# A change to a kernel

A Trainium2 kernel in raw Bass. Each change is traced through the code before it is run; then its result is given, and at the end why.

## The inputs

From the reference program:

~~~python
D_MODEL = 1024
BATCH = 1
SEQ = 256
DEPTH = 2
CHUNK = 64
WINDOW = 128
WINDOW_CHUNKS = WINDOW // CHUNK
EPS = 1e-6
NEG_INF = -1e30
N_Q_HEADS = 8
N_KV_HEADS = 2
HEAD_DIM = 64
ATTN_WIDTH = N_Q_HEADS * HEAD_DIM
KV_WIDTH = N_KV_HEADS * HEAD_DIM
GLA_HEADS = 4
GLA_WIDTH = D_MODEL - ATTN_WIDTH
GLA_HEAD_V = GLA_WIDTH // GLA_HEADS
GLA_KEY_WIDTH = GLA_WIDTH // 2
GLA_HEAD_K = GLA_KEY_WIDTH // GLA_HEADS
GATE_RANK = 16
GATE_TAU = 16.0
D_FF = 2816
IN_COLS = ATTN_WIDTH + 2 * KV_WIDTH + 2 * GLA_KEY_WIDTH + GLA_WIDTH + GATE_RANK + GLA_WIDTH
kernel_name = "hymba_swa_sink_gla_macaron"
_drawn_inputs = setup_inputs
def setup_inputs(seed: int = 0) -> dict:
    key = jax.random.key(seed)
    ks = jax.random.split(key, 24)
    nrm = lambda k, shape, scale: jax.random.normal(k, shape, jnp.float32) * scale
    gain = lambda k, shape: 1.0 + 0.02 * jax.random.normal(k, shape, jnp.float32)
    L, D, F = DEPTH, D_MODEL, D_FF
    return {
        "x": jax.random.normal(ks[0], (BATCH, SEQ, D), jnp.float32),
        "ffn1_norm": gain(ks[1], (L, D)),
        "ffn1_w_gate": nrm(ks[2], (L, D, F), D ** -0.5),
        "ffn1_w_up": nrm(ks[3], (L, D, F), D ** -0.5),
        "ffn1_w_down": nrm(ks[4], (L, F, D), F ** -0.5),
        "mix_norm": gain(ks[5], (L, D)),
        "w_in": nrm(ks[6], (L, D, IN_COLS), D ** -0.5),
        "attn_sinks": nrm(ks[7], (L, N_Q_HEADS), 0.5),
        "attn_out_norm": gain(ks[8], (L, ATTN_WIDTH)),
        "gla_gate_up": nrm(ks[9], (L, GATE_RANK, GLA_KEY_WIDTH), GATE_RANK ** -0.5),
        "gla_gate_bias": nrm(ks[10], (L, GLA_KEY_WIDTH), 0.1),
        "gla_out_norm": gain(ks[11], (L, GLA_HEAD_V)),
        "w_out": nrm(ks[12], (L, D, D), D ** -0.5),
        "ffn2_norm": gain(ks[13], (L, D)),
        "ffn2_w_gate": nrm(ks[14], (L, D, F), D ** -0.5),
        "ffn2_w_up": nrm(ks[15], (L, D, F), D ** -0.5),
        "ffn2_w_down": nrm(ks[16], (L, F, D), F ** -0.5),
        "final_norm": gain(ks[17], (D,)),
    }
def setup_inputs(seed=0):
    import zlib
    import numpy as np
    out = dict(_drawn_inputs(seed))
    spreads = {}
    factors = {'ffn1_norm': 3.634,
     'attn_out_norm': 13.384,
     'gla_gate_bias': 2.728,
     'gla_out_norm': 20.429,
     'ffn2_norm': 6.114,
     'final_norm': 8.248,
     'attn_sinks': 4.845}
    for name, (base, spread) in spreads.items():
        noise = np.random.default_rng([zlib.crc32(name.encode()), seed]).standard_normal(out[name].shape)
        drawn = base * np.exp(spread * noise) if base else spread * noise
        out[name] = __import__('jax').numpy.asarray(drawn.astype(out[name].dtype))
    for name, factor in factors.items():
        out[name] = (out[name] * factor).astype(out[name].dtype)
    return out
~~~

## The kernel

This version passes the check below. Parts that the changes do not touch are left out, as marked.

~~~python
from contextlib import ExitStack
import concourse.bass as bass
from concourse import mybir
F32 = mybir.dt.float32
F32R = mybir.dt.float32r
I32 = mybir.dt.int32
ALU = mybir.AluOpType
ACT = mybir.ActivationFunctionType
AX = mybir.AxisListType
P = 128
SEQ = 256
D = 1024
DEPTH = 2
KT = D // P
TT = SEQ // P
FF = 2816
UC = 256
GROUPS = FF // UC
FT = UC // P
# ... lines 20 to 22 left out
HD = 64
# ... lines 24 to 27 left out
EPS = 1e-6
SLOT = KT * UC
WIDE = UC + RANK
# ... lines 31 to 43 left out
MU = 15
LU = 2 * FU + MU
# ... lines 46 to 52 stand in the diff
(M_KV, M_V1, M_Q0, M_Q1, M_QG, M_KG, M_V0, M_R0, M_R1, M_WO) = range(10)
PAIRED = [M_Q0, M_Q1, M_WO, M_WO + 1, M_WO + 2]
BLOCKS = ((1, 64, 192), (0, 256, 128))
# ... lines 56 to 62 stand in the diff
def trunk(nc, xt, par_d, gain0_d, cst_d, fg, fu, fd, w_in, w_out, out):
    ctx = ExitStack()
    with ctx:
        def sb(name, shape, dt=F32):
            return ctx.enter_context(nc.sbuf_tensor(name, shape, dt))
        def sem(name):
            return ctx.enter_context(nc.semaphore(name))
        raw = sb("raw", [P, 3, KT * WIDE])
        whi = sb("whi", [P, 3, KT * WIDE], F32R)
# ... lines 72 to 78 stand in the diff
        sq = sb("sq", [P, KT, SEQ])
        sqsum = sb("sqsum", [P, SEQ])
        sqsum_a = sb("sqsum_a", [P, SEQ])
        par = sb("par", [P, NPAR])
        gain0 = sb("gain0", [P, KT])
# ... lines 84 to 87 left out
        rs_a = sb("rs_a", [P, 8])
        rs_y = sb("rs_y", [P, 8])
        rcol = sb("rcol", [P, TT])
        rB = sb("rB", [P, SEQ])
        work = sb("work", [P, 4 * FT, SEQ])
# ... lines 93 to 96 left out
        hhi = [h_parts[:, i] for i in range(2)]
        hlo = [h_parts[:, 2 + i] for i in range(2)]
# ... lines 99 to 115 left out
        S = sb("S", [P, HEADS, 3 * P])
# ... lines 117 to 130 left out
        mixhi = [at_parts[:, 0, k, :] for k in range(4)] + [xhi[:, k, :] for k in range(4, KT)]
        mixlo = [at_parts[:, 1, k, :] for k in range(4)] + [xlo[:, k, :] for k in range(4, KT)]
        ps = [ctx.enter_context(nc.psum_tensor(f"ps{i}", [P, 512], F32)) for i in range(8)]
        acc = [ps[4 + i][:, :].rearrange("p (m t) -> p m t", m=2) for i in range(4)]
        def tiles(bank):
            return ps[bank][:, :].rearrange("p (m t) -> p m t", m=2)
        def split_views(slot, width, halves):
            r, h, lo = raw[:, slot, 0:width], whi[:, slot, 0:width], wlo[:, slot, 0:width]
            if halves:
                r = r.rearrange("p (h n c) -> p h n c", h=2, c=HD)
                h, lo = (w.rearrange("p (n h c) -> p h n c", h=2, c=HD) for w in (h, lo))
            return r, h, lo
        ident = cst[:, K_ID:K_ID + P]
        dist = cst[:, K_DIST:K_DIST + SEEN]
        mask = cst[:, K_MASK:K_MASK + P].bitcast(I32)
# ... lines 146 to 153 stand in the diff
        s_par = sem("par_loaded")
        s_cst = sem("cst_loaded")
# ... lines 156 to 158 left out
        hi_done = sem("hi_done")
        lo_done = sem("lo_done")
        unit_done = sem("unit_done")
        acc_pair = sem("acc_pair")
        resid_up = sem("resid_up")
# ... lines 164 to 166 left out
        sum_step = sem("sum_step")
        r_copied = sem("r_copied")
# ... lines 169 to 174 stand in the diff
            sem(n) for n in ("a_done", "silu_done", "u_done", "h_done", "hhi_done", "hlo_done"))
        kv_ev, lr_tok_ev, lr_ps, lr_ev, q_ev = (sem(n) for n in ("kv_ev", "lr_tok_ev", "lr_ps", "lr_ev", "q_ev"))
# ... lines 177 to 190 left out
        asq_done, asum_done, ass_done, rA_ps = (
            sem(n) for n in ("asq_done", "asum_done", "ass_done", "rA_ps"))
        osq_done, oss_done, rG_ps = (
# ... lines 194 to 207 stand in the diff
                sp.wait_ge(lo_done, 3 * turn + slot - 2)
                sp.sem_inc(waits_met, 1)
                dst = raw[:, slot, 0:width]
                if shape:
                    dst = dst.rearrange(*shape[0], **shape[1])
                sp.dma_start(dst, src).then_inc(loaded[slot], 16)
# ... lines 214 to 217 left out
            def down_unit(w, l, g):
                return w[bass.ds(l, 1), bass.ds(g * UC, UC), :].rearrange("a (k p) c -> p (a k) c", p=P)
            def group0(f, l, turn):
                load(0, turn, up_unit(fg[f], l, 0), SLOT, by_k)
                load(1, turn, up_unit(fu[f], l, 0), SLOT, by_k)
            def group(f, l, g, turn):
# ... lines 224 to 244 stand in the diff
                    load(0, t0 + 1, up_unit(fu[0], l, 1), SLOT, by_k)
                load(1, t0 + 1, down_unit(fd[0], l, 0), SLOT, by_f)
                sp.wait_ge(xlo_done, KT * (3 * l + 1))
                sp.sem_inc(waits_met, 1)
                sp.dma_start(par[:, :], par_d[bass.ds(l, 1), :, :].rearrange("a p n -> p (a n)")).then_inc(s_par, 16)
# ... lines 250 to 256 left out
                for i in range(MU):
# ... lines 258 to 260 left out
                    elif i in PAIRED:
# ... lines 262 to 265 left out
                        else:
                            ks = WO_K[i - M_WO]
# ... lines 268 to 270 left out
                        sp.wait_ge(lo_done, 3 * (tm + i // 3) + i % 3 - 2)
                        sp.sem_inc(waits_met, 1)
                        sp.dma_start(*halves[0]).then_inc(half_loaded[i % 3], 16)
                        sp.dma_start(*halves[1]).then_inc(loaded[i % 3], 16)
                        continue
                    else:
                        ks = WO_K[i - M_WO]
# ... lines 278 to 283 left out
                with sp.Fori(1, GROUPS) as g:
                    group(1, l, g, t1)
                load(2, t1 + GROUPS - 1, down_unit(fd[1], l, GROUPS - 1), SLOT, by_f)
# ... lines 287 to 296 stand in the diff
                pe.matmul(o, w_hi, x_hi, start=start, stop=False, skip_group_check=True)
                pe.matmul(o, w_hi, x_lo, start=False, stop=False, skip_group_check=True)
                return pe.matmul(o, w_lo, x_hi, start=False, stop=stop, skip_group_check=True)
            def split_ready(slot, turn):
# ... lines 301 to 306 stand in the diff
                    last = three(o, w_hi, w_lo, xhi[:, k, :], xlo[:, k, :], k == 0, k == KT - 1)
                return last
            def up(slot, turn, bank):
                split_ready(slot, turn)
# ... lines 311 to 333 stand in the diff
                for t in range(TT):
                    last = pe.matmul(ps[3][:, t:t + 1], sqsum[:, t * P:(t + 1) * P], ones[:, 0:1],
                                     start=True, stop=True, skip_group_check=True)
                last.then_inc(ss_done, 1)
            def spread(o, call, y, n):
                pe.wait_ge(rs_step, RS * (call + 1))
                for i in range(n):
                    last = pe.transpose(o[i // 4][:, i % 4 * P:(i % 4 + 1) * P], y[:, i:i + 1].to_broadcast([P, P]), ident)
                return last
            def spread_r(call, y):
                spread([ps[3][:, 256:512]], call, y, TT).then_inc(rb_ps, 1)
            def up_pairs(bank, slot, v):
                for p in range(KT // 2):
                    for ft in range(FT):
                        for k in (2 * p, 2 * p + 1):
                            if ft == 0:
                                pe.wait_ge(xlo_done, KT * v + k + 1)
                            w_hi, w_lo = weights(slot, k, UC, ft * P, P)
                            last = three(tiles(bank)[:, ft, :], w_hi, w_lo, xhi[:, k, :], xlo[:, k, :],
# ... lines 353 to 400 stand in the diff
                        for k in (2 * p, 2 * p + 1):
                            w_hi, w_lo = weights(0, k, UC, ft * P, P)
                            last = three(tiles(1)[:, ft, :], w_hi, w_lo, xhi[:, k, :], xlo[:, k, :],
                                         k == 0 and ft == 0, k == KT - 1)
                last.then_inc(unit_done, 1)
            def begin_ffn(v, t):
# ... lines 407 to 409 left out
                pe.wait_ge(resid_up, 4 * (v + 1))
                up_tile(tiles(7)[:, 0, :], 1, 0)
                square_sums(v)
                up_tile(tiles(7)[:, 1, :], 1, 1).then_inc(unit_done, 1)
            def ffn(f, l):
# ... lines 415 to 419 left out
                else:
                    split_ready(2, t)
                    up_tile(tiles(0)[:, 0, :], 2, 0)
                    spread_r(5 * l + 4 * f, rs_y)
                    up_tile(tiles(0)[:, 1, :], 2, 1).then_inc(unit_done, 1)
                    up(0, t + 1, 1)
                pe.wait_ge(hlo_done, grp + 1)
                if f:
# ... lines 428 to 444 stand in the diff
                for ft in range(FT):
                    last = up_tile(o[:, ft, :], slot, ft)
                    if ft == 0 and between:
                        between()
                last.then_inc(unit_done, 1)
            def project_tokens(i, t, outs, between=None):
                slot, turn = i % 3, t + i // 3
                split_ready(slot, turn)
                per = WIDTH[i] // KT
                for tt in range(TT):
                    for k in range(KT):
                        w_hi, w_lo = weights(slot, k, per, 0, per)
# ... lines 457 to 460 left out
                last.then_inc(unit_done, 1)
# ... lines 462 to 481 left out
            def mix(l):
# ... lines 483 to 611 left out
                for i in range(M_WO, MU - 1):
                    slot, turn = i % 3, t + i // 3
                    split_ready(slot, turn)
                    ks = WO_K[i - M_WO]
                    if ks[0] < 4:
                        pe.wait_ge(mlo_done, 4 * l + 1 + ks[0] // 2)
                    else:
                        pe.wait_ge(mlo_done, 4 * l + 3)
                    for n, k in enumerate(ks):
                        for m in range(KT):
                            w_hi, w_lo = weights(slot, n, D, m * P, P)
                            last = three(acc[m // 2][:, m % 2, :], w_hi, w_lo, mixhi[k], mixlo[k],
                                         k == 0 and m % 2 == 0, False)
                    last.then_inc(unit_done, 1)
                    if i == M_WO + 1:
                        pe.wait_ge(o_ev, 2 * ev)
# ... lines 628 to 634 stand in the diff
                pe.matmul(ps[3][:, 0:P], ones[:, :], ones[:, :], start=True, stop=True, skip_group_check=True)
            pe.wait_ge(s_set, SETS)
            for l in range(DEPTH):
# ... lines 638 to 641 left out
                if l < DEPTH - 1:
                    begin_ffn(3 * (l + 1), (l + 1) * TURNS)
            def column_sums(squares, first=False, last=False):
                for t in range(TT):
# ... lines 646 to 657 stand in the diff
            def split_hi(slot, turn, width=SLOT, halves=False):
                act.wait_ge(loaded[slot], 16 * (turn if slot else turn - 1))
                act.wait_ge(unit_done, ST + 3 * turn + slot - 2)
# ... lines 661 to 672 stand in the diff
                    for m in (2 * p, 2 * p + 1):
                        nc.scalar.activation(xhi[:, m, :], resid[:, m, :], ACT.Copy,
                                             scale=gain[:, m:m + 1]).then_inc(xhi_done, 1)
            def squares():
                for half in range(2):
                    four = slice(4 * half, 4 * half + 4)
                    nc.scalar.activation(sq[:, four, :], resid[:, four, :], ACT.Square).then_inc(sq_done, 1)
# ... lines 680 to 682 left out
            def h_hi(hb, n, turn=None):
                act.wait_ge(h_done, n + 1)
                if turn is not None:
                    act.wait_ge(unit_done, ST + 3 * turn + 2)
                nc.scalar.activation(hhi[hb][:, :, :], h32[:, :, :], ACT.Copy).then_inc(hhi_done, 1)
# ... lines 688 to 708 left out
            def mix(l):
# ... lines 710 to 727 left out
                for tt in range(TT):
                    nc.scalar.activation(lr_tok[:, tt, :], ps[1 + tt][:, UC:WIDE], ACT.Copy,
                                         scale=rcol[:, tt:tt + 1]).then_inc(lr_tok_ev, 1)
# ... lines 731 to 774 left out
                for b in range(2):
# ... lines 776 to 778 left out
                    nc.scalar.activation(sq[:, 2 * b:2 * b + 2, :], at32[:, 2 * b:2 * b + 2, :],
                                         ACT.Square).then_inc(asq_done, 1)
                def mixed_hi(dst, src):
                    nc.scalar.activation(dst, src, ACT.Copy).then_inc(mhi_done, 1)
# ... lines 783 to 788 left out
                for b in range(2):
                    act.wait_ge(o_ps, 2 * l + b + 1)
                    nc.scalar.copy(o32[:, b:4:2, :], tiles(1 + b)).then_inc(o_ev, 1)
                    act.wait_ge(o_ev, 2 * l + b + 1)
                    nc.scalar.activation(sq[:, 4 + b:8:2, :], o32[:, b:4:2, :],
                                         ACT.Square).then_inc(osq_done, 1)
# ... lines 795 to 798 left out
                split_mix(13)
                for b in range(2):
# ... lines 801 to 823 stand in the diff
                    split_hi(0, t0 + MIX_TURN, WIDTH[0])
# ... lines 825 to 844 left out
            def scaled(m):
                nc.scalar.activation(work[:, m, :], resid[:, m, :], ACT.Copy,
                                     scale=par[:, G_NEXT + m:G_NEXT + m + 1]).then_inc(scaled_done, 1)
            for p in range(KT // 2 - 1):
                act.wait_ge(resid_up, 4 * v + p + 1)
                nc.scalar.activation(sq[:, 2 * p:2 * p + 2, :], resid[:, 2 * p:2 * p + 2, :],
                                     ACT.Square).then_inc(sq_done, 1)
# ... lines 852 to 854 left out
            for m in (KT - 2, KT - 1):
                act.wait_ge(resid_up, 4 * v + m - 2)
# ... lines 857 to 862 stand in the diff
                dve.wait_ge(hi_done, 3 * turn + slot + 1)
                r, h, lo = split_views(slot, width, halves)
                nc.vector.tensor_tensor(lo, r, h.bitcast(F32), ALU.subtract).then_inc(lo_done, 1)
            def gain_lo(v, m, gain):
                dve.wait_ge(xhi_done, KT * v + m + 1)
                nc.vector.scalar_tensor_tensor(out=xlo[:, m, :], in0=resid[:, m, :], scalar=gain[:, m:m + 1],
# ... lines 869 to 893 stand in the diff
                    if p and gain is not None:
                        gain_lo(v, 2 * p - 2, gain)
                        gain_lo(v, 2 * p - 1, gain)
# ... lines 897 to 918 stand in the diff
            def flat(a, b):
                return sq[:, a:b, :].rearrange("p m t -> p (m t)")
            def sum_squares(v, steps):
                dve.wait_ge(sq_done, 2 * v)
                nc.vector.tensor_tensor(flat(0, 4), flat(0, 4), flat(4, 8), ALU.add).then_inc(sum_step, 1)
# ... lines 924 to 930 stand in the diff
            def r_tiles(n):
                return rB[:, :].unsqueeze(1).to_broadcast([P, n, SEQ])
            def gate_out(n, unit, bank=0):
                dve.wait_ge(unit_done, ST + unit + 1)
                nc.vector.tensor_tensor(a32[:, :, :], tiles(bank), r_tiles(2), ALU.mult).then_inc(a_done, 1)
            def up_out(n, unit, bank=1):
                dve.wait_ge(unit_done, ST + unit + 1)
                nc.vector.tensor_tensor(u32[:, :, :], tiles(bank), r_tiles(2), ALU.mult).then_inc(u_done, 1)
                dve.wait_ge(u_done, n + 1)
                dve.wait_ge(silu_done, n + 1)
                nc.vector.tensor_tensor(h32[:, :, :], s32[:, :, :], u32[:, :, :], ALU.mult).then_inc(h_done, 1)
            def h_lo(hb, n):
                dve.wait_ge(hhi_done, n + 1)
                nc.vector.tensor_tensor(hlo[hb][:, :, :], h32[:, :, :], hhi[hb][:, :, :].bitcast(F32),
                                        ALU.subtract).then_inc(hlo_done, 1)
            def ffn(f, l, v, after):
                t = l * TURNS + FFN_TURN[f]
                grp = (2 * l + f) * GROUPS
                norm_r(v, 5 * l + 4 * f, rs_y)
                if l or f:
# ... lines 951 to 963 stand in the diff
                with dve.Fori(1, GROUPS - 1) as g:
# ... lines 965 to 976 left out
            def mix(l):
# ... lines 978 to 982 left out
                def done(i):
                    dve.wait_ge(unit_done, ST + 3 * t + i + 1)
# ... lines 985 to 1072 left out
                nc.vector.tensor_tensor(kend[:, :, :], kg[:, :, :], bd[:, :, :], ALU.mult).then_inc(kend_done, 1)
                normalised(0)
                normalised(1)
                for b in range(2):
                    dve.wait_ge(A_ps, 2 * l + b + 1)
                    dve.sem_inc(waits_met, 1)
                    nc.vector.copy_predicated(AT[:, 4 * b:4 * b + 4, :], mask.unsqueeze(1).to_broadcast([P, 4, P]),
                                              ps[3 + b][:, :].rearrange("p (a t) -> p a t", a=4)).then_inc(A_ev, 1)
# ... lines 1081 to 1085 left out
                for c in (1, 2):
                    dve.wait_ge(st_done, 5 * l + 2 * c - 1)
                    for j in range(2):
                        new = upd[c][:, j, :]
                        last_token = (c + 1) * CHUNK - 1
                        nc.vector.scalar_tensor_tensor(out=Sta[:, c, j, :], in0=Sta[:, c - 1, j, :],
                                                       scalar=eb[:, j, last_token:last_token + 1], in1=new,
                                                       op0=ALU.mult, op1=ALU.add).then_inc(st_done, 1)
# ... lines 1094 to 1100 stand in the diff
                done(M_R0)
                nc.vector.tensor_tensor(sg[:, 0:2, :], tiles(0), r_tiles(2), ALU.mult).then_inc(rg_ev, 1)
# ... lines 1103 to 1110 left out
                def mixed_lo(b, dst, src, hi):
                    dve.wait_ge(mhi_done, 4 * l + b + 1)
                    nc.vector.tensor_tensor(dst, src, hi.bitcast(F32), ALU.subtract
                                            ).then_inc(mlo_done, 1)
                for b in range(2):
# ... lines 1116 to 1122 stand in the diff
                dve.wait_ge(sg_done, 2 * ev)
                nc.vector.scalar_tensor_tensor(out=o32[:, :, :].rearrange("p a b -> p (a b)"),
# ... lines 1125 to 1127 left out
                                               op0=ALU.mult, op1=ALU.mult).then_inc(og_done, 1)
# ... lines 1129 to 1131 left out
                for b in range(2):
                    o = o32[:, 2 * b:2 * b + 2, :]
                    nc.vector.tensor_tensor(o, o, tiles(1 + b), ALU.mult).then_inc(am_done, 1)
                for b in range(2):
                    two = slice(4 + 2 * b, 6 + 2 * b)
# ... lines 1137 to 1142 left out
            dve.wait_ge(s_keep, 1)
            nc.vector.memset(keep[:, :].rearrange("p (c t) -> p c t", c=NCH)[:, :, 0:1], 0.0).then_inc(s_set, 1)
# ... lines 1145 to 1164 stand in the diff
                t0 = l * TURNS
                t1 = t0 + FFN_TURN[1]
# ... lines 1167 to 1184 left out
                split_lo(2, t1)
                ffn(1, l, 3 * l + 2, to_next)
# ... lines 1187 to 1202 stand in the diff
                return nc.gpsimd.tensor_tensor(o, a, b, ALU.add)
            def flat(a, b):
                return sq[:, a:b, :].rearrange("p m t -> p (m t)")
            pool.wait_ge(sq_done, 2 * (3 * DEPTH - 1) + 2)
            add(flat(2, 4), flat(0, 2), flat(2, 4)).then_inc(sqsum_done, 1)
# ... lines 1208 to 1216 stand in the diff
        return np.ascontiguousarray(g.reshape(-1, P).T)
    x = np.ascontiguousarray(a["x"][0].T.reshape(KT, P, SEQ).transpose(1, 0, 2))
    par = np.zeros((DEPTH, P, NPAR), np.float32)
    for l in range(DEPTH):
# ... lines 1221 to 1243 left out
def kernel(**inputs):
# ... lines 1245 to 1248 left out
    x, par, gain0 = _layouts(a)
# ... lines 1250 to 1261 left out
~~~

## The check

Each version is built for the chip and then run in the instruction-level simulator with its race detector on. The run must end, and the outputs must be finite and agree with the reference within bounds. A version can fail by a data race, a semaphore race, a deadlock, NaN or inf, wrong values, a read of memory that it has not written, or a refusal by the build. The simulator fills memory that was never written with NaN and refuses most reads of bytes that still belong to an earlier tile.

## Change 1, to the kernel above

~~~diff
--- before.py
+++ after.py
@@ -46,7 +46,8 @@
 FFN_TURN = (0, (FU + MU) // 3)
 MIX_TURN = FU // 3
 TURNS = LU // 3
-PIECES = KT // 2
+FIRST = [(0,), (1,), (2, 3), (4, 5), (6, 7)]
+LAST = len(FIRST) - 1
 QUEUED = 2
 WO_K = [(0,), (1,), (2, 3), (4,), (5,), (6, 7)]
 WIDTH = [SLOT, KT * WIDE] + [SLOT] * 7 + [D * len(ks) for ks in WO_K]
@@ -56,7 +57,8 @@
 ST = 1
 WARM = 16
 SETS = 4
-RS = 12
+ENDS = [(0, 2), (2, 4), (4, 5), (5, 6), (6, 8)]
+RS = 8
 MAGIC = float(0x5F3759DF)
 def head(s):
     return s // 2 + 4 * (s % 2)
@@ -72,7 +74,7 @@
         wlo = sb("wlo", [P, 3, KT * WIDE], F32R)
         resid = sb("resid", [P, KT, SEQ])
         rs_v = sb("rs_v", [P, 8])
-        rs_t = sb("rs_t", [P, 8], I32)
+        sb("rs_gap", [P, 8])
         sb("gap_x", [P, 96])
         xhi = sb("xhi", [P, KT, SEQ], F32R)
         xlo = sb("xlo", [P, KT, SEQ], F32R)
@@ -146,8 +148,9 @@
         loaded = [sem(f"loaded{i}") for i in range(3)]
         waits_met = sem("waits_met")
         half_loaded = [sem(f"half_loaded{i}") for i in range(3)]
-        s_x = [sem(f"x_loaded{p}") for p in range(KT // 2)]
-        s_piece = [[sem(f"piece{u}_{p}") if u else s_x[p] for p in range(PIECES)] for u in range(4)]
+        s_x = [sem(f"x_loaded{p}") for p in range(len(FIRST))]
+        s_piece = [[sem(f"piece{u}_{p}") for p in range(len(FIRST))] for u in range(3)]
+        s_fourth = [sem(f"fourth{p}") for p in range(KT // 2)]
         hi_piece, lo_piece = sem("hi_piece"), sem("lo_piece")
         first_sq = sem("first_sq")
         s_gain0 = sem("gain0_loaded")
@@ -169,6 +172,7 @@
         sqsum_done = sem("sqsum_done")
         ss_done = sem("ss_done")
         rs_step = sem("rs_step")
+        eps_in = sem("eps_in")
         rb_ps = sem("rb_ps")
         rb_done = sem("rb_done")
         a_done, silu_done, u_done, h_done, hhi_done, hlo_done = (
@@ -194,14 +198,14 @@
             sem(n) for n in ("osq_done", "oss_done", "rG_ps"))
         am_done, mhi_done, mlo_done = sem("am_done"), sem("mhi_done"), sem("mlo_done")
         scaled_done = sem("scaled_done")
-        s_fin = [sem(f"fin{p}") for p in range(KT // 2)]
+        s_fin = [sem(f"fin{p}") for p in range(len(ENDS))]
         s_out = sem("stored")
         block = ctx.enter_context(nc.Block())
-        def first_piece(q, u, p):
+        def first_piece(q, u, ks, signal):
             w, c = ((fg[0], 0), (fu[0], 0), (fg[0], UC), (fu[0], UC))[u]
-            q.dma_start(raw[:, u % 3, 2 * p * UC:(2 * p + 2) * UC].rearrange("p (k c) -> p k c", k=2),
-                        w[0, 2 * p * P:(2 * p + 2) * P, c:c + UC].rearrange("(k p) c -> p k c", p=P)
-                        ).then_inc(s_piece[u][p], 16)
+            q.dma_start(raw[:, u % 3, ks[0] * UC:(ks[-1] + 1) * UC].rearrange("p (k c) -> p k c", k=len(ks)),
+                        w[0, ks[0] * P:(ks[-1] + 1) * P, c:c + UC].rearrange("(k p) c -> p k c", p=P)
+                        ).then_inc(signal, 16)
         @block.sync
         def _(sp):
             def load(slot, turn, src, width, shape):
@@ -224,21 +228,20 @@
                 load(2, turn + g - 1, up_unit(fg[f], l, g), SLOT, by_k)
                 load(0, turn + g, up_unit(fu[f], l, g), SLOT, by_k)
                 load(1, turn + g, down_unit(fd[f], l, g - 1), SLOT, by_f)
-            for p in range(PIECES):
-                two = slice(2 * p, 2 * p + 2)
-                sp.dma_start(resid[:, two, :], xt[:, two, :]).then_inc(s_x[p], 16)
-                if p >= QUEUED:
-                    first_piece(sp, 0, p)
-                first_piece(sp, 1, p)
-                first_piece(sp, 2, p)
+            sp.dma_start(gain0[:, :], gain0_d).then_inc(s_gain0, 16)
+            for p, ks in enumerate(FIRST):
+                sp.dma_start(resid[:, ks[0]:ks[-1] + 1, :], xt[:, ks[0]:ks[-1] + 1, :]).then_inc(s_x[p], 16)
+                for u in range(3):
+                    if u or p >= QUEUED:
+                        first_piece(sp, u, ks, s_piece[u][p])
             sp.dma_start(cst[:, :], cst_d).then_inc(s_cst, 16)
-            for p in range(PIECES):
-                if p < PIECES - 1:
-                    sp.wait_ge(lo_piece, 3 * p + 1)
+            for p in range(KT // 2):
+                if p + 1 < LAST:
+                    sp.wait_ge(lo_piece, 3 * (p + 1) + 1)
                 else:
                     sp.wait_ge(lo_done, 1)
                 sp.sem_inc(waits_met, 1)
-                first_piece(sp, 3, p)
+                first_piece(sp, 3, (2 * p, 2 * p + 1), s_fourth[p])
             for l in range(DEPTH):
                 t0 = l * TURNS
                 if l:
@@ -287,10 +290,11 @@
                 if l < DEPTH - 1:
                     group0(0, l + 1, t0 + TURNS)
                     load(2, t0 + TURNS, up_unit(fg[0], l + 1, 1), SLOT, by_k)
-            for m in range(KT // 2):
-                sp.wait_ge(s_fin[m], 1)
-                sp.dma_start(out[:, 2 * m:2 * m + 2, :], sq[:, 2 * m:2 * m + 2, :]).then_inc(s_out, 16)
-            sp.wait_ge(s_out, 16 * (KT // 2))
+            for n in (0, 1, 3):
+                a, b = ENDS[n]
+                sp.wait_ge(s_fin[n], 1)
+                sp.dma_start(out[:, a:b, :], sq[:, a:b, :]).then_inc(s_out, 16)
+            sp.wait_ge(s_out, 16 * len(ENDS))
         @block.tensor
         def _(pe):
             def three(o, w_hi, w_lo, x_hi, x_lo, start, stop):
@@ -301,6 +305,8 @@
                 pe.wait_ge(lo_done, 3 * turn + slot + 1)
             def weights(slot, k, per, a, n):
                 return (whi[:, slot, k * per + a:k * per + a + n], wlo[:, slot, k * per + a:k * per + a + n])
+            def sum_of(m, alone):
+                return tiles(2)[:, 0, :] if alone and m == KT - 1 else acc[m // 2][:, m % 2, :]
             def up_tile(o, slot, ft):
                 for k in range(KT):
                     w_hi, w_lo = weights(slot, k, UC, ft * P, P)
@@ -311,23 +317,23 @@
                 for ft in range(FT):
                     last = up_tile(tiles(bank)[:, ft, :], slot, ft)
                 last.then_inc(unit_done, 1)
-            def down(slot, turn, hb, first):
+            def down(slot, turn, hb, first, alone=False):
                 split_ready(slot, turn)
                 for ft in range(FT):
                     for m in range(KT):
                         w_hi, w_lo = weights(slot, ft, D, m * P, P)
-                        last = three(acc[m // 2][:, m % 2, :], w_hi, w_lo, hhi[hb][:, ft, :], hlo[hb][:, ft, :],
-                                     first and ft == 0 and m % 2 == 0, False)
+                        last = three(sum_of(m, alone), w_hi, w_lo, hhi[hb][:, ft, :], hlo[hb][:, ft, :],
+                                     first and ft == 0 and (m % 2 == 0 or (alone and m == KT - 1)), False)
                 last.then_inc(unit_done, 1)
-            def finish(slot, turn, per_k, x_hi, x_lo, pairs):
+            def finish(slot, turn, per_k, x_hi, x_lo, alone=False):
                 split_ready(slot, turn)
                 for m in range(KT):
                     for n, (h, lo) in enumerate(zip(x_hi, x_lo)):
                         w_hi, w_lo = weights(slot, n, per_k, m * P, P)
-                        last = three(acc[m // 2][:, m % 2, :], w_hi, w_lo, h, lo, False, n == len(x_hi) - 1)
+                        last = three(sum_of(m, alone), w_hi, w_lo, h, lo, False, n == len(x_hi) - 1)
                     if m == KT - 1:
                         last.then_inc(unit_done, 1)
-                    elif m % 2:
+                    elif m % 2 or (alone and m == KT - 2):
                         last.then_inc(acc_pair, 1)
             def square_sums(v):
                 pe.wait_ge(sqsum_done, v + 1)
@@ -353,48 +359,48 @@
                                          k == 0 and ft == 0, k == KT - 1)
                 last.then_inc(unit_done, 1)
             def piece_hi(u, p, bank):
-                if p < PIECES - 1:
+                if p < LAST:
                     pe.wait_ge(hi_piece, 3 * p + u + 1)
                 else:
                     pe.wait_ge(hi_done, u + 1)
-                for k in (2 * p, 2 * p + 1):
+                for k in FIRST[p]:
                     for ft in range(FT):
                         pe.matmul(tiles(bank)[:, ft, :], weights(u, k, UC, ft * P, P)[0], xhi[:, k, :],
                                   start=k == 0 and ft == 0, stop=False, skip_group_check=True)
             def piece_lo(u, p, bank):
-                for k in (2 * p, 2 * p + 1):
+                for k in FIRST[p]:
                     pe.wait_ge(xlo_done, k + 1)
                     for ft in range(FT):
                         pe.matmul(tiles(bank)[:, ft, :], weights(u, k, UC, ft * P, P)[0], xlo[:, k, :],
                                   start=False, stop=False, skip_group_check=True)
-                if p < PIECES - 1:
+                if p < LAST:
                     pe.wait_ge(lo_piece, 3 * p + u + 1)
                 else:
                     split_ready(u, 0)
-                for k in (2 * p, 2 * p + 1):
+                for k in FIRST[p]:
                     for ft in range(FT):
                         last = pe.matmul(tiles(bank)[:, ft, :], weights(u, k, UC, ft * P, P)[1], xhi[:, k, :],
                                          start=False, stop=k == KT - 1, skip_group_check=True)
-                if p == PIECES - 1:
+                if p == LAST:
                     last.then_inc(unit_done, 1)
             def first_units():
-                for p in range(PIECES):
+                for p in range(len(FIRST)):
                     piece_hi(0, p, 2)
-                    if p == 0:
+                    if p < 2:
                         piece_hi(1, p, 7)
                     piece_lo(0, p, 2)
-                    if p:
+                    if p >= 2:
                         piece_hi(1, p, 7)
                     piece_hi(2, p, 0)
                     piece_lo(1, p, 7)
                     piece_lo(2, p, 0)
-                    if p == PIECES - 2:
+                    if p == LAST - 1:
                         square_sums(0)
                 pe.wait_ge(s_cst, 16)
                 spread_r(0, rs_y)
-                for p in range(PIECES):
-                    if p < PIECES - 1:
-                        pe.wait_ge(lo_piece, 3 * (PIECES - 1) + p + 1)
+                for p in range(KT // 2):
+                    if p < KT // 2 - 1:
+                        pe.wait_ge(lo_piece, 3 * LAST + p + 1)
                     else:
                         split_ready(0, 1)
                     for ft in range(FT):
@@ -428,17 +434,18 @@
                     pe.wait_ge(resid_up, 4 * (3 * l + 3))
                 else:
                     pe.wait_ge(resid_up, 4 * (3 * l + 1))
-                down(1, t + 1, 0, True)
+                alone = f == 1 and l == DEPTH - 1
+                down(1, t + 1, 0, True, alone)
                 with pe.Fori(2, GROUPS) as g:
                     pe.wait_ge(a_done, grp + g)
                     up(2, t + g - 1, 0)
                     pe.wait_ge(u_done, grp + g)
                     up(0, t + g, 1)
                     pe.wait_ge(hlo_done, grp + g)
-                    down(1, t + g, 0, False)
+                    down(1, t + g, 0, False, alone)
                 pe.wait_ge(hlo_done, grp + GROUPS)
                 finish(2, t + GROUPS - 1, D, [hhi[1][:, i, :] for i in range(FT)],
-                       [hlo[1][:, i, :] for i in range(FT)], True)
+                       [hlo[1][:, i, :] for i in range(FT)], alone)
             def project(i, t, o, between=None):
                 slot, turn = i % 3, t + i // 3
                 split_ready(slot, turn)
@@ -628,7 +635,7 @@
                         spread([ps[1], ps[2]], 5 * l + 3, rs_y, 8).then_inc(rG_ps, 1)
                 pe.wait_ge(mlo_done, 4 * ev)
                 i, ks = MU - 1, WO_K[-1]
-                finish(i % 3, t + i // 3, D, [mixhi[k] for k in ks], [mixlo[k] for k in ks], True)
+                finish(i % 3, t + i // 3, D, [mixhi[k] for k in ks], [mixlo[k] for k in ks])
             pe.sem_inc(unit_done, ST)
             pe.wait_ge(s_set, 1)
             for _ in range(WARM):
@@ -646,12 +653,15 @@
                     done = pe.matmul(ps[3][:, t:t + 1], squares[:, t * P:(t + 1) * P], ones[:, 0:1],
                                      start=first and t == 0, stop=last, skip_group_check=True)
                 return done
-            for m in range(4, KT):
+            def tile_sums(m, **flags):
                 pe.wait_ge(sq_done, 2 * (3 * DEPTH - 1) + (3 if m < 6 else m - 2))
-                column_sums(sq[:, m, :], first=m == 4)
+                return column_sums(sq[:, m, :], **flags)
+            tile_sums(4, first=True)
+            tile_sums(5)
+            tile_sums(6)
             pe.wait_ge(sqsum_done, 3 * DEPTH + 2)
-            last = column_sums(sqsum[:, :], last=True)
-            last.then_inc(ss_done, 1)
+            column_sums(sqsum[:, :])
+            tile_sums(7, last=True).then_inc(ss_done, 1)
             spread_r(5 * DEPTH, rs_y)
         @block.scalar
         def _(act):
@@ -661,12 +671,16 @@
                 r, h, _ = split_views(slot, width, halves)
                 nc.scalar.activation(h, r, ACT.Copy).then_inc(hi_done, 1)
             def first_hi(u, p):
-                act.wait_ge(s_piece[u][p], 16 if u else 32)
-                if u == 3:
-                    act.wait_ge(unit_done, ST + 1)
+                act.wait_ge(s_piece[u][p], 16)
+                c = slice(FIRST[p][0] * UC, (FIRST[p][-1] + 1) * UC)
+                nc.scalar.activation(whi[:, u, c], raw[:, u, c], ACT.Copy
+                                     ).then_inc(hi_piece if p < LAST else hi_done, 1)
+            def fourth_hi(p):
+                act.wait_ge(s_fourth[p], 16)
+                act.wait_ge(unit_done, ST + 1)
                 c = slice(2 * p * UC, (2 * p + 2) * UC)
-                nc.scalar.activation(whi[:, u % 3, c], raw[:, u % 3, c], ACT.Copy
-                                     ).then_inc(hi_piece if p < PIECES - 1 else hi_done, 1)
+                nc.scalar.activation(whi[:, 0, c], raw[:, 0, c], ACT.Copy
+                                     ).then_inc(hi_piece if p < KT // 2 - 1 else hi_done, 1)
             def gains(v, gain):
                 for p in range(KT // 2):
                     act.wait_ge(resid_up, 4 * v + p + 1)
@@ -801,23 +815,22 @@
                     act.wait_ge(am_done, 4 * l + b + 3)
                     mixed_hi(xhi[:, 4 + 2 * b:6 + 2 * b, :], o32[:, 2 * b:2 * b + 2, :])
                 split_mix(14)
-            act.dma_start(gain0[:, :], gain0_d).then_inc(s_gain0, 16)
             for p in range(QUEUED):
-                first_piece(act, 0, p)
+                first_piece(act, 0, FIRST[p], s_piece[0][p])
             act.wait_ge(s_set, SETS)
             nc.scalar.activation(unread[:, :], ones[:, 0:2], ACT.Copy).then_inc(table_in, 1)
             act.wait_ge(s_gain0, 16)
-            for p in range(PIECES):
-                act.wait_ge(s_x[p], 32)
-                for m in (2 * p, 2 * p + 1):
+            for p, ks in enumerate(FIRST):
+                act.wait_ge(s_x[p], 16)
+                for m in ks:
                     nc.scalar.activation(xhi[:, m, :], resid[:, m, :], ACT.Copy,
                                          scale=gain0[:, m:m + 1]).then_inc(xhi_done, 1)
                 for u in range(3):
                     first_hi(u, p)
-                two = slice(2 * p, 2 * p + 2)
-                nc.scalar.activation(sq[:, two, :], resid[:, two, :], ACT.Square).then_inc(first_sq, 1)
-            for p in range(PIECES):
-                first_hi(3, p)
+                some = slice(ks[0], ks[-1] + 1)
+                nc.scalar.activation(sq[:, some, :], resid[:, some, :], ACT.Square).then_inc(first_sq, 1)
+            for p in range(KT // 2):
+                fourth_hi(p)
             for l in range(DEPTH):
                 t0 = l * TURNS
                 def to_mixer():
@@ -857,6 +870,12 @@
                 nc.scalar.activation(sq[:, m, :], resid[:, m, :], ACT.Square).then_inc(sq_done, 1)
             for m in range(4, KT):
                 scaled(m)
+            act.wait_ge(rb_ps, v + 1)
+            nc.scalar.copy(rB[:, :], ps[3][:, 256:512]).then_inc(r_copied, 1)
+            for n in (4, 2):
+                a, b = ENDS[n]
+                act.wait_ge(s_fin[n], 1)
+                act.dma_start(out[:, a:b, :], sq[:, a:b, :]).then_inc(s_out, 16)
         @block.vector
         def _(dve):
             def split_lo(slot, turn, width=SLOT, halves=False):
@@ -869,25 +888,37 @@
                                                in1=xhi[:, m, :].bitcast(F32), op0=ALU.mult, op1=ALU.subtract
                                                ).then_inc(xlo_done, 1)
             def first_lo(u, p):
-                if p < PIECES - 1:
-                    dve.wait_ge(hi_piece, 3 * p + u + 1 if u < 3 else 3 * (PIECES - 1) + p + 1)
+                if p < LAST:
+                    dve.wait_ge(hi_piece, 3 * p + u + 1)
                 else:
                     dve.wait_ge(hi_done, u + 1)
-                c, slot = slice(2 * p * UC, (2 * p + 2) * UC), u % 3
-                nc.vector.tensor_tensor(wlo[:, slot, c], raw[:, slot, c], whi[:, slot, c].bitcast(F32), ALU.subtract
-                                        ).then_inc(lo_piece if p < PIECES - 1 else lo_done, 1)
+                c = slice(FIRST[p][0] * UC, (FIRST[p][-1] + 1) * UC)
+                nc.vector.tensor_tensor(wlo[:, u, c], raw[:, u, c], whi[:, u, c].bitcast(F32), ALU.subtract
+                                        ).then_inc(lo_piece if p < LAST else lo_done, 1)
+            def fourth_lo(p):
+                if p < KT // 2 - 1:
+                    dve.wait_ge(hi_piece, 3 * LAST + p + 1)
+                else:
+                    dve.wait_ge(hi_done, 4)
+                c = slice(2 * p * UC, (2 * p + 2) * UC)
+                nc.vector.tensor_tensor(wlo[:, 0, c], raw[:, 0, c], whi[:, 0, c].bitcast(F32), ALU.subtract
+                                        ).then_inc(lo_piece if p < KT // 2 - 1 else lo_done, 1)
             def residual(v, last_unit, scale, gain):
                 for p in range(KT // 2):
+                    if p == 3 and gain is None:
+                        for m in range(2):
+                            x = resid[:, KT - 2 + m, :]
+                            if m == 0:
+                                dve.wait_ge(acc_pair, 3 * v + 1)
+                            else:
+                                dve.wait_ge(unit_done, ST + last_unit + 1)
+                            nc.vector.scalar_tensor_tensor(out=x, in0=(acc[p] if m == 0 else tiles(2))[:, 0, :], scalar=scale,
+                                                           in1=x, op0=ALU.mult, op1=ALU.add).then_inc(resid_up, 1)
+                        continue
                     if p < 3:
                         dve.wait_ge(acc_pair, 3 * (v - 1) + p + 1)
                     else:
                         dve.wait_ge(unit_done, ST + last_unit + 1)
-                    if p == 3 and gain is None:
-                        for m in range(2):
-                            x = resid[:, KT - 2 + m, :]
-                            nc.vector.scalar_tensor_tensor(out=x, in0=acc[p][:, m, :], scalar=scale, in1=x,
-                                                           op0=ALU.mult, op1=ALU.add).then_inc(resid_up, 1)
-                        continue
                     x = resid[:, 2 * p:2 * p + 2, :]
                     nc.vector.scalar_tensor_tensor(out=x, in0=acc[p], scalar=scale, in1=x,
                                                    op0=ALU.mult, op1=ALU.add).then_inc(resid_up, 1)
@@ -897,22 +928,29 @@
                 if gain is not None:
                     gain_lo(v, KT - 2, gain)
                     gain_lo(v, KT - 1, gain)
-            def rsqrt(call, sums, n, count, y):
-                base = RS * call
-                v, t, a = rs_v[:, 0:n], rs_t[:, 0:n], rs_a[:, 0:n]
+            def rsqrt(call, s, n, count, y):
+                base, a = RS * call, rs_a[:, 0:n]
+                scale = 0.375 * count ** 0.5
                 def then(k, ins):
                     ins.then_inc(rs_step, 1)
                     if k < RS:
                         dve.wait_ge(rs_step, base + k)
-                then(1, nc.vector.tensor_scalar(v, sums, 1.0 / count, EPS, ALU.mult, ALU.add))
-                then(2, nc.vector.tensor_scalar(t, v.bitcast(I32), 1, None, ALU.logical_shift_right))
-                then(3, nc.vector.tensor_scalar(y.bitcast(I32), t, -1.0, MAGIC, ALU.mult, ALU.add))
-                for k in (4, 7, 10):
-                    then(k, nc.vector.tensor_tensor(a, y, y, ALU.mult))
-                    then(k + 1, nc.vector.scalar_tensor_tensor(out=a, in0=a, scalar=-0.5, in1=v,
-                                                               op0=ALU.mult, op1=ALU.mult))
-                    then(k + 2, nc.vector.scalar_tensor_tensor(out=y, in0=a, scalar=1.5, in1=y,
-                                                               op0=ALU.add, op1=ALU.mult))
+                then(1, nc.vector.tensor_scalar(y.bitcast(I32), s.bitcast(I32), -0.5, MAGIC, ALU.mult, ALU.add))
+                then(2, nc.vector.tensor_tensor(a, y, y, ALU.mult))
+                then(3, nc.vector.scalar_tensor_tensor(out=a, in0=a, scalar=-0.5 * scale, in1=s,
+                                                       op0=ALU.mult, op1=ALU.mult))
+                then(4, nc.vector.scalar_tensor_tensor(out=y, in0=a, scalar=1.5 * scale, in1=y,
+                                                       op0=ALU.add, op1=ALU.mult))
+                then(5, nc.vector.tensor_tensor(a, y, y, ALU.mult))
+                then(6, nc.vector.scalar_tensor_tensor(out=a, in0=a, scalar=1.0 / scale ** 2, in1=s,
+                                                       op0=ALU.mult, op1=ALU.mult))
+                then(7, nc.vector.scalar_tensor_tensor(out=a, in0=a, scalar=-10.0 / 3.0, in1=a,
+                                                       op0=ALU.add, op1=ALU.mult))
+                then(8, nc.vector.scalar_tensor_tensor(out=y, in0=a, scalar=5.0, in1=y,
+                                                       op0=ALU.add, op1=ALU.mult))
+            def add_eps(o, x, y, count):
+                return nc.vector.scalar_tensor_tensor(out=o, in0=x, scalar=EPS * count / P, in1=y,
+                                                      op0=ALU.add, op1=ALU.add)
             def norm_r(v, call, y):
                 dve.wait_ge(ss_done, v + 1)
                 rsqrt(call, ps[3][:, 0:TT], TT, D, y[:, 0:TT])
@@ -924,7 +962,7 @@
                 dve.wait_ge(sum_step, steps + 1)
                 nc.vector.tensor_tensor(flat(0, 2), flat(0, 2), flat(2, 4), ALU.add).then_inc(sum_step, 1)
                 dve.wait_ge(sum_step, steps + 2)
-                nc.vector.tensor_tensor(sqsum[:, :], sq[:, 0, :], sq[:, 1, :], ALU.add).then_inc(sqsum_done, 1)
+                add_eps(sqsum[:, :], sq[:, 0, :], sq[:, 1, :], D).then_inc(sqsum_done, 1)
             def norm_b(v):
                 dve.wait_ge(rb_ps, v + 1)
                 nc.vector.tensor_copy(rB[:, :], ps[3][:, 256:512]).then_inc(rb_done, 1)
@@ -951,13 +989,13 @@
                     split_lo(0, t + 1)
                 else:
                     for p in range(2):
-                        first_lo(3, p)
+                        fourth_lo(p)
                 norm_b(v)
                 dve.wait_ge(rb_done, v + 1)
                 gate_out(grp, 3 * t, 2)
                 if not (l or f):
-                    for p in range(2, PIECES):
-                        first_lo(3, p)
+                    for p in range(2, KT // 2):
+                        fourth_lo(p)
                 up_out(grp, 3 * t + 1, 7)
                 split_lo(1, t + 1)
                 h_lo(0, grp)
@@ -1094,7 +1132,7 @@
                 dve.wait_ge(asq_done, 2 * ev)
                 nc.vector.tensor_tensor(flat(0, 2), flat(0, 2), flat(2, 4), ALU.add).then_inc(sum_step, 1)
                 dve.wait_ge(sum_step, 7 * l + 6)
-                nc.vector.tensor_tensor(sqsum_a[:, :], sq[:, 0, :], sq[:, 1, :], ALU.add).then_inc(asum_done, 1)
+                add_eps(sqsum_a[:, :], sq[:, 0, :], sq[:, 1, :], 512).then_inc(asum_done, 1)
                 split_mix(9)
                 dve.wait_ge(ass_done, ev)
                 rsqrt(5 * l + 2, ps[3][:, 0:TT], TT, 512, rs_y[:, 0:TT])
@@ -1116,7 +1154,9 @@
                     two = slice(2 * b, 2 * b + 2)
                     mixed_lo(b, at_parts[:, 1, two, :], at32[:, two, :], at_parts[:, 0, two, :])
                 dve.wait_ge(oss_done, ev)
-                rsqrt(5 * l + 3, ps[3][:, 0:8], 8, P, rs_y[:, 0:8])
+                nc.vector.tensor_scalar(rs_v[:, :], ps[3][:, 0:8], EPS * P, None, ALU.add).then_inc(eps_in, 1)
+                dve.wait_ge(eps_in, ev)
+                rsqrt(5 * l + 3, rs_v[:, :], 8, P, rs_y[:, 0:8])
                 done(M_R1)
                 nc.vector.tensor_tensor(sg[:, 2:4, :], tiles(0), r_tiles(2), ALU.mult).then_inc(rg_ev, 1)
                 split_mix(11)
@@ -1145,20 +1185,20 @@
             nc.vector.memset(S[:, :, 0:64], 0.0).then_inc(s_set, 1)
             dve.wait_ge(s_set, SETS)
             dve.wait_ge(s_gain0, 16)
-            for p in range(PIECES):
-                dve.wait_ge(s_x[p], 32)
-                for m in (2 * p, 2 * p + 1):
+            for p, ks in enumerate(FIRST):
+                dve.wait_ge(s_x[p], 16)
+                for m in ks:
                     gain_lo(0, m, gain0)
                 for u in range(3):
                     first_lo(u, p)
-                if p:
+                if p >= 2:
                     dve.wait_ge(first_sq, p + 1)
-                    if p > 1:
-                        dve.wait_ge(sum_step, p - 1)
-                    nc.vector.tensor_tensor(flat(0, 2), flat(0, 2), flat(2 * p, 2 * p + 2), ALU.add
+                    if p > 2:
+                        dve.wait_ge(sum_step, p - 2)
+                    nc.vector.tensor_tensor(flat(0, 2), flat(0, 2), flat(ks[0], ks[-1] + 1), ALU.add
                                             ).then_inc(sum_step, 1)
             dve.wait_ge(sum_step, 3)
-            nc.vector.tensor_tensor(sqsum[:, :], sq[:, 0, :], sq[:, 1, :], ALU.add).then_inc(sqsum_done, 1)
+            add_eps(sqsum[:, :], sq[:, 0, :], sq[:, 1, :], D).then_inc(sqsum_done, 1)
             dve.sem_inc(resid_up, KT // 2)
             dve.wait_ge(s_cst, 16)
             for l in range(DEPTH):
@@ -1187,16 +1227,15 @@
             v = 3 * DEPTH
             residual(v, 3 * DEPTH * TURNS - 1, 0.5, None)
             dve.wait_ge(sqsum_done, 3 * DEPTH + 1)
-            nc.vector.tensor_tensor(sqsum[:, :], sq[:, 2, :], sq[:, 3, :], ALU.add).then_inc(sqsum_done, 1)
+            add_eps(sqsum[:, :], sq[:, 2, :], sq[:, 3, :], D).then_inc(sqsum_done, 1)
             dve.wait_ge(ss_done, v + 1)
             rsqrt(5 * DEPTH, ps[3][:, 0:TT], TT, D, rs_y[:, 0:TT])
             dve.wait_ge(rb_ps, v + 1)
             dve.wait_ge(scaled_done, KT)
-            nc.vector.tensor_copy(rB[:, :], ps[3][:, 256:512]).then_inc(r_copied, 1)
-            for p in range(KT // 2 - 1):
-                nc.vector.tensor_tensor(sq[:, 2 * p:2 * p + 2, :], work[:, 2 * p:2 * p + 2, :],
-                                        ps[3][:, 256:512].unsqueeze(1).to_broadcast([P, 2, SEQ]),
-                                        ALU.mult).then_inc(s_fin[p], 1)
+            for n, (a, b) in enumerate(ENDS[:-1]):
+                nc.vector.tensor_tensor(sq[:, a:b, :], work[:, a:b, :],
+                                        ps[3][:, 256:512].unsqueeze(1).to_broadcast([P, b - a, SEQ]),
+                                        ALU.mult).then_inc(s_fin[n], 1)
         @block.gpsimd
         def _(pool):
             def add(o, a, b):
@@ -1208,9 +1247,10 @@
             pool.wait_ge(scaled_done, KT)
             pool.wait_ge(ss_done, 3 * DEPTH + 1)
             pool.wait_ge(r_copied, 1)
-            nc.gpsimd.tensor_tensor(sq[:, KT - 2:KT, :], work[:, KT - 2:KT, :],
-                                    rB[:, :].unsqueeze(1).to_broadcast([P, 2, SEQ]), ALU.mult
-                                    ).then_inc(s_fin[KT // 2 - 1], 1)
+            a, b = ENDS[-1]
+            nc.gpsimd.tensor_tensor(sq[:, a:b, :], work[:, a:b, :],
+                                    rB[:, :].unsqueeze(1).to_broadcast([P, b - a, SEQ]), ALU.mult
+                                    ).then_inc(s_fin[len(ENDS) - 1], 1)
 def _layouts(a):
     import numpy as np
     def tiles(g):
~~~

### Trace

1. Hunks in order.
- Constants: `PIECES` goes. `FIRST` has five pieces, `LAST` = 4, `ENDS` has five ranges, and `RS` goes from 12 to 8.
- `rs_t` becomes a gap, `rs_gap`, of 32 bytes per partition.
- Semaphores: `s_x` ×5, `s_piece` 3×5, `s_fourth` ×4, `eps_in`, `s_fin` ×5.
- `first_piece` takes its k list and signal. SP loads `gain0`, the pieces and the fourth unit.
- Stores: SP issues n = 0, 1, 3 and ACT issues 4, 2.
- PE: `sum_of`/`alone` moves m = 7 of the last FFN to bank 2. `first_units` is re-indexed and the final column sums are reordered.
- ACT: `first_hi`/`fourth_hi`, the input loop, and a final copy of `ps[3]` to `rB`.
- DVE: `first_lo`/`fourth_lo`, the last residual, the new `rsqrt`, `add_eps`, and final products over `ENDS[:-1]`.
- Pool: product over `ENDS[-1]`.

2. First loads. p=0 brings k=0, p=1 brings k=1, and p=4 brings k=6,7. ACT's queue carries unit 0 for p=0,1. SP carries unit 0 for p≥2 (`if u or p >= QUEUED`), and units 1 and 2 always. Every piece has its own semaphore with a single 16, so `wait_ge(s_piece[u][p], 16)` and `wait_ge(s_x[p], 16)` are full completions. `gain0` is still covered by `s_gain0` on both readers.

3. Does the fourth unit overwrite `raw` slot 0 too early? p=0 covers k=0,1, so it needs unit 0 of pieces 0 and 1. `lo_piece` for (p'=1, u=0) is 3+1 = 4, and the wait is `3 * (p + 1) + 1` = 4. p=1 needs piece 2: 7 against 7. p=2 needs piece 3: 10 against 10. p=3 fails `p + 1 < LAST` and takes `lo_done` 1, which is piece 4. All exact.

4. `hi_piece` rises to 12 in the input loop, then 13, 14, 15 from `fourth_hi(0..2)`. `hi_done` reaches 3, then 4. `fourth_lo` waits `3 * LAST + p + 1` = 13, 14, 15, then `hi_done` 4. PE waits the same values of `lo_piece`, then `split_ready(0, 1)`, that is `lo_done` 4. Reuse of `whi`/`wlo` slot 0 is closed by `act.wait_ge(unit_done, ST + 1)`, which fires once unit 0 has used both.

5. Is there a cycle at the start? PE at p=3 runs `square_sums(0)`, which needs `sqsum_done` 1. DVE reaches that after `first_lo(u, 4)`, which needs only ACT. ACT reaches `first_hi(u, 4)` without PE. `fourth_hi` waits for unit 0, whose last piece PE finishes after that point. DVE runs `norm_r` before `fourth_lo`. No cycle.

6. PE in `first_units`: piece 0 does `piece_hi` with `start` at k=0, ft=0 for banks 2, 7 and 0, each before its low part. ft=1 finds its bits clear and overwrites, by the Trainium skill's page on PSUM. Later k never start. `stop` is at k=7.

7. First squares: p=2 adds tiles 2,3 after `first_sq` 3. p=3 waits `sum_step` 1 and p=4 waits 2. The total is 3, which the following wait and the later `steps` numbers assume.

8. `rsqrt` algebra. The seed y0 comes from the bits of s. Step 3 gives a = -0.5·c·s·y0², and step 4 gives y = c·y0·(1.5 − 0.5·s·y0²) = c·y1, with c = 0.375·√count. Step 6 gives w = s·y1². Steps 7 and 8 multiply by w² − (10/3)w + 5. Since (15 − 10w + 3w²)/8 = 0.375·(5 − 10w/3 + w²), the result is √count/√s. The seed error of about 3.4% falls to about 0.2% and then to about 1e-8. The seed's integer arithmetic in fp32 rounds to about 128 units, which is harmless.

9. Epsilon. `add_eps` puts EPS·count/128 in each of 128 partitions, and the column sum gives EPS·count. It is applied once per norm: D for the trunk norms, 512 for attention, and only on `sqsum` at the end. The per-head case adds `EPS * P` to `rs_v`, then waits `eps_in` at `ev`. Operands: steps 3 and 6 have one PSUM tensor (`s`) and one SBUF tensor, which the PSUM page allows. `s.bitcast(I32)` is a 4-byte read. `rs_v` is written before it is read.

10. `ps[3]` is now read at steps 1, 3 and 6. Can PE write bank 3 meanwhile? `spread` waits `RS * (call + 1)`, after step 8. Trunk and final norms have only banks 0, 2 and 7 in use before that. For call 5l+2, the per-head sums must follow it. The lines around those sums are left out, so that order is not visible. Other `rs_step` waits, if any, are also unseen.

11. Last FFN. m=7 goes to `tiles(2)[:, 0, :]` with its own start at ft=0 of the first `down`. Is bank 2 free? Its last reader is `gate_out(grp, 3*t, 2)`, whose result feeds silu, h and `hlo_done` grp+1, which PE waits for before `down`. The loop's `up` calls then use banks 0 and 1 only. m=6 starts bank 7, whose earlier reader `up_out(..., 7)` lies in the same chain.

12. `acc_pair`: five rounds of 3 give 15. The last round gives 16, 17, 18 at m=1,3,5 and 19 at m=6. DVE waits 16 to 18, then `3 * v + 1` = 19 with v=6, and reads bank 7 while PE writes bank 2. m=7 waits for the final `unit_done`. `resid_up` still rises by 5, matching ACT's 4v+4 and 4v+5.

13. Final sums: `sq_done` waits are 13, 13, 14, then `sqsum_done` 8 (6 + Pool + DVE), then 15. Each producer needs nothing later in PE's stream. Tile 4 starts the group and tile 7 carries `ss_done`. Reuse of `sq` as output is covered by `ss_done`.

14. Final copy. ACT runs `act.wait_ge(rb_ps, v + 1)` then reads `ps[3][:, 256:512]`. DVE waits `rb_ps` and `scaled_done`, then reads the same range. Is this ordered? No: the two reads can overlap in bank 3. The bytes do not change, so there is no read/write hazard, and PE has no later write. The Trainium skill's PSUM page does list ScalarE-read with VectorE-read on one bank and quadrant as a collision on the chip. Whether the race detector counts two reads is not shown, and this stays open. The `rB` overwrite is ordered: its earlier DVE readers feed the chain that leads to `rb_ps`.

15. Stores: `s_fin[0..3]` come from DVE, and `s_fin[4]` from Pool after `r_copied`. Stores number 3 + 2, so `s_out` reaches 80 = `16 * len(ENDS)`, the only wait value. Ranges 0-2, 2-4, 4-5, 5-6, 6-8 cover all tiles. ACT issues its stores after its copy, so Pool is not blocked.

16. Weighing. Counts, ranges and algebra all close. The riskiest new access is the pair of unordered reads of bank 3 in step 14, with the bank-3 reads of step 10 second. For the data, `rb_ps` closes the first, since PE's write is complete and nothing writes later. The new bank 2 sum is closed by `hlo_done` grp+1. The forecast is a pass, with a bank conflict as the main alternative.

Verdict before the run: it passes the check (chance of passing: 75 in 100).

### Result

The version failed with a data race.

~~~text
PsumBankConflict: PSUM bank conflict (core 0): DVE READ(ps3) and the earlier Activation READ(ps3) both use PSUM bank 3, partitions 0-31, and nothing orders them: the earlier instruction is Activation instruction #461 and engine DVE is only synchronized with Activation instructions through #460.
Prior Instruction I-4830 : ACT TensorCopy wait:S[rb_ps]>=7 out=[dt.float32@rB_set:[[256, 128], [1, 256]]] in=[dt.float32@ps3_set+256:[[512, 128], [1, 256]]]  update:S[r_copied]++1
Current Instruction I-5870 : DVE TensorTensor wait:S[scaled_done]>=8 out=[dt.float32@sq_set:[[2048, 128], [1, 512]]] in=[dt.float32@work_set:[[2048, 128], [1, 512]], dt.float32@ps3_set+256:[[512, 128], [0, 2], [1, 256]]] op=AluOpType.mult  update:S[fin0]++1
~~~

## Trying a fix

Step 14 left this open: ACT #461 (I-4830) copies `ps3` into `rB`, while DVE I-5870 reads bank 3 after only `rb_ps` and `scaled_done` (#460). The products must wait for `r_copied`; having ACT wait for them instead would delay Pool.

~~~diff
--- before.py
+++ after.py
@@ -1233,4 +1233,5 @@
             dve.wait_ge(rb_ps, v + 1)
             dve.wait_ge(scaled_done, KT)
+            dve.wait_ge(r_copied, 1)
             for n, (a, b) in enumerate(ENDS[:-1]):
                 nc.vector.tensor_tensor(sq[:, a:b, :], work[:, a:b, :],
~~~

`r_copied` rises when the ACT copy completes, so all four DVE products that read bank 3 follow it. The copy needs only `rb_ps`, which PE signals from earlier DVE steps, so no cycle forms, and ACT's stores come after the copy. Both `r_copied` waits use its one increment. The remaining risk is a fault hidden behind this one, in the Pool product, the stores split over two queues, or the values of the new `rsqrt`. A pass is expected. Chance of passing: 90 in 100.

The patched version passed the check.

The run confirms that the wait closes the reported conflict and that no other check failed behind it; the patched version was not run on a chip. The patch cures the fault: the DVE products now start after ACT's copy. It gives up the overlap of the copy with those products. Another place is an ACT wait for `s_fin[3]` before its copy, which would hold back Pool's product as well.

## Why change 1 failed

The PSUM page of the Trainium skill counts ScalarE-read with VectorE-read on one bank and quadrant as a collision. A chip would be exposed too if the reads overlapped: the page measured wrong data and status 1004 for this pairing (this kernel: not run). Before the change DVE made the copy itself with `nc.vector.tensor_copy(rB[:, :], ps[3][:, 256:512])`, so copy and products stood on one queue.

The trace in hindsight. Step 14 had the exact pair, but left the matter open because "Whether the race detector counts two reads is not shown". The check's own list names a data race and does not say whether two reads of one PSUM bank count, but the page that step 14 cited includes read with read. With nothing ordering the two reads, that page was ground to forecast a failure by a bank conflict.

The step also reasoned that "The bytes do not change, so there is no read/write hazard". That tests bytes, while the page's rule goes by bank × quadrant, and its measurements show wrong data for colliding readers.

Step 16 repeated the slip with "For the data, `rb_ps` closes the first". `rb_ps` orders PE's write before each read and orders neither reader against the other. The recounts of `acc_pair`, `sq_done` and `s_out` in steps 12, 13 and 15 hold.

To carry over. When a PSUM access moves to another engine, look for a chain of semaphores that orders it against every access of that bank and quadrant by the other engines, reads included; a shared wait on the producer does not order two readers against each other.
